# A change to a kernel

A Trainium2 kernel in Tile. Each change is traced through the code before it is run; then its result is given, and at the end why.

## The inputs

From the reference program:

~~~python
D_MODEL = 1024
BATCH = 1
SEQ = 1024
DEPTH = 1
CHUNK = 64
Q_BLOCK = 128
SB_HEADS = 8
SB_HEAD_DIM = 64
SB_WIDTH = SB_HEADS * SB_HEAD_DIM
GLA_HEADS = 4
GLA_KEY_WIDTH = D_MODEL // 2
GLA_VALUE_WIDTH = D_MODEL
GLA_DK = GLA_KEY_WIDTH // GLA_HEADS
GLA_DV = GLA_VALUE_WIDTH // GLA_HEADS
GLA_GATE_RANK = 16
GLA_GATE_TAU = 16.0
D_FF = 4 * D_MODEL
EPS = 1e-6
SPLIT_SIZES = (SB_WIDTH, SB_WIDTH, SB_WIDTH,
               GLA_KEY_WIDTH, GLA_KEY_WIDTH, GLA_VALUE_WIDTH, GLA_VALUE_WIDTH, GLA_GATE_RANK,
               D_MODEL, D_MODEL)
D_IN = 3 * SB_WIDTH + 2 * GLA_KEY_WIDTH + 2 * GLA_VALUE_WIDTH + GLA_GATE_RANK + 2 * D_MODEL
kernel_name = 'hybrid_stickbreak_gla_sqrelu_block'
_drawn_inputs = setup_inputs
def setup_inputs(seed: int = 0) -> dict:
    key = jax.random.key(seed)
    ks = jax.random.split(key, 16)
    f32 = jnp.float32
    def w(k, shape, fan_in):
        return jax.random.normal(k, shape, f32) * (fan_in ** -0.5)
    def gain(k, shape):
        return 1.0 + 0.02 * jax.random.normal(k, shape, f32)
    return {
        'x': jax.random.normal(ks[0], (BATCH, SEQ, D_MODEL), f32),
        'norm_mix': gain(ks[1], (DEPTH, D_MODEL)),
        'w_in': w(ks[2], (DEPTH, D_MODEL, D_IN), D_MODEL),
        'w_gate_up': w(ks[3], (DEPTH, GLA_GATE_RANK, GLA_KEY_WIDTH), GLA_GATE_RANK),
        'b_gate_up': 0.1 * jax.random.normal(ks[4], (DEPTH, GLA_KEY_WIDTH), f32),
        'gla_norm': gain(ks[5], (DEPTH, GLA_DV)),
        'w_proj_sb': w(ks[6], (DEPTH, SB_WIDTH, D_MODEL), SB_WIDTH),
        'w_proj_gla': w(ks[7], (DEPTH, GLA_VALUE_WIDTH, D_MODEL), GLA_VALUE_WIDTH),
        'w_out': w(ks[8], (DEPTH, D_MODEL, D_MODEL), D_MODEL),
        'norm_mlp': gain(ks[9], (DEPTH, D_MODEL)),
        'w_ff1': w(ks[10], (DEPTH, D_MODEL, D_FF), D_MODEL),
        'w_ff2': w(ks[11], (DEPTH, D_FF, D_MODEL), D_FF),
        'norm_final': gain(ks[12], (D_MODEL,)),
    }
def setup_inputs(seed=0):
    import zlib
    import numpy as np
    out = dict(_drawn_inputs(seed))
    spreads = {}
    factors = {'norm_mix': 3.29,
     'b_gate_up': 3.939,
     'gla_norm': 8.0,
     'norm_mlp': 10.855,
     'norm_final': 8.254}
    for name, (base, spread) in spreads.items():
        noise = np.random.default_rng([zlib.crc32(name.encode()), seed]).standard_normal(out[name].shape)
        drawn = base * np.exp(spread * noise) if base else spread * noise
        out[name] = __import__('jax').numpy.asarray(drawn.astype(out[name].dtype))
    for name, factor in factors.items():
        out[name] = (out[name] * factor).astype(out[name].dtype)
    return out
~~~

## The kernel

This version passes the check below. Parts that the changes do not touch are left out, as marked.

~~~python
from contextlib import ExitStack
import concourse.bass as bass
import concourse.tile as tile
from concourse import mybir
from concourse.masks import make_identity
from concourse._compat import with_exitstack
F32 = mybir.dt.float32
F32R = mybir.dt.float32r
I32 = mybir.dt.int32
AF = mybir.ActivationFunctionType
ALU = mybir.AluOpType
PSUM = bass.MemoryType.PSUM
DRAM = bass.MemoryType.DRAM
P = 128
T = 1024
D = 1024
NT = T // P
KT = D // P
HALF = 512
FF = 4096
NF = FF // P
EPS = 1e-6
SB_PAIRS = 4
SB_D = 64
G_HEADS = 4
DV = 256
RANK = 16
TAU = 16.0
LEVELS = (64, 32, 16, 8, 4, 2)
GLA_FILL = (1, 1, 0, 1, 1, 0, 1, 3)
VG_AHEAD = 1
VG_START = 2
MASK_AFTER = 4
WG_AFTER = 2
SB_GATES = (1, 2, 1)
SB_FILL = ((1, 1, 1, 1, 2, 2, 2, 2), (0, 1, 2, 1, 1, 1, 1, 1), (0, 1, 1, 1, 1, 1, 0, 1), (0, 2, 1, 2, 2, 1, 1, 1))
SBQ, SBK, SBV = 0, 512, 1024
GQ, GK, GV, GO, GL = 1536, 2048, 2560, 3584, 4608
GATE_A, GATE_B = 4624, 5648
@with_exitstack
def hybrid_block_kernel(ctx, tc, x, norm_mix, w_in, w_gate_up, b_gate_up, gla_norm, w_proj_sb, w_proj_gla,
                        w_out, norm_mlp, w_ff1, w_ff2, norm_final, out):
    nc = tc.nc
    x, out = x[0], out[0]
    w_in, w_gate_up, w_proj_sb, w_proj_gla = w_in[0], w_gate_up[0], w_proj_sb[0], w_proj_gla[0]
    w_out, w_ff1, w_ff2 = w_out[0], w_ff1[0], w_ff2[0]
    const = ctx.enter_context(tc.tile_pool(name="const", bufs=1))
    wp = ctx.enter_context(tc.tile_pool(name="wp", bufs=2))
    dram = ctx.enter_context(tc.tile_pool(name="dram", bufs=1, space=DRAM))
    small = ctx.enter_context(tc.tile_pool(name="small", bufs=4))
    nc.scalar.preload_act_table_set("natural_log_exp_and_others")
    ident = const.tile([P, P], F32, name="ident")
    make_identity(nc, ident)
    mhalf = const.tile([P, 1], F32, name="mhalf")
    nc.vector.memset(mhalf, -0.5)
    one = const.tile([P, 1], F32, name="one")
    nc.vector.memset(one, 1.0)
    mix_b = dram.tile([KT, P, T], F32, name="mix_b")
    gate_a = dram.tile([KT, P, T], F32, name="gate_a")
    gate_b = dram.tile([KT, P, T], F32, name="gate_b")
    o_gla = dram.tile([KT, P, T], F32, name="o_gla")
    o_sb = [dram.tile([P, T], F32, name=f"o_sb{p}") for p in range(SB_PAIRS)]
    x2_d = [dram.tile([P, D], F32, name=f"x2_d{tt}") for tt in range(NT)]
    def split_sb(hi, lo, src, hi_eng, lo_eng=nc.vector):
        if hi_eng is nc.scalar:
            nc.scalar.copy(out=hi, in_=src)
        else:
            hi_eng.tensor_copy(out=hi, in_=src)
        lo_eng.tensor_tensor(out=lo, in0=src, in1=hi.bitcast(F32), op=ALU.subtract)
    def load_w(shape, pieces, pool=None, tag="w", lo_eng=nc.vector, bufs=2):
        pool = pool or wp
        raw = wp.tile(shape, F32, tag="raw", name="raw", bufs=2)
        for dst, src in pieces(raw):
            nc.sync.dma_start(out=dst, in_=src)
        hi = pool.tile(shape, F32R, tag=tag + "hi", name="whi", bufs=bufs)
        lo = pool.tile(shape, F32R, tag=tag + "lo", name="wlo", bufs=bufs)
        split_sb(hi, lo, raw, nc.scalar, lo_eng)
        return hi, lo
    def load_cols(w, c0, nk=KT):
        return load_w([P, nk, P], lambda r: [(r, w[:, c0:c0 + P].rearrange("(k p) c -> p k c", p=P))])
    def load_nat(w, c0, pool=None, tag="w", lo_eng=nc.vector):
        return [load_w([P, 4, DV], lambda r: [(r, w[kh * 512:(kh + 1) * 512, c0:c0 + DV].rearrange("(k p) c -> p k c", p=P))],
                       pool=pool, tag=tag, lo_eng=lo_eng)
                for kh in range(2)]
    rstd_ins = []
    def rstd_of(ss, n):
        ms = small.tile([P, 1], F32, tag="ms", name="ms")
        if n == 1:
            nc.vector.tensor_scalar(out=ms, in0=ss, scalar1=EPS, scalar2=None, op0=ALU.add)
        else:
            nc.vector.scalar_tensor_tensor(out=ms, in0=ss[:, 0:1], scalar=EPS, in1=ss[:, 1:2], op0=ALU.add, op1=ALU.add)
        r = small.tile([P, 1], F32, tag="rstd", name="rstd")
        rstd_ins.append(nc.gpsimd.tensor_tensor(out=r, in0=ms, in1=mhalf, op=ALU.pow).ins)
        return r
    def square_sum(out, in_, ss, n):
        return nc.scalar.activation(out=out, in_=in_, func=AF.Square, scale=float(n) ** -0.5, accum_out=ss).ins
    def mm3(ps, sh, sl, mh, ml, first, last):
        nc.tensor.matmul(ps, lhsT=sh, rhs=mh, start=first, stop=False)
        nc.tensor.matmul(ps, lhsT=sh, rhs=ml, start=False, stop=False)
        nc.tensor.matmul(ps, lhsT=sl, rhs=mh, start=False, stop=last)
    big = ctx.enter_context(tc.tile_pool(name="big", bufs=1))
    def big_tiles(shape, name):
        return [tuple(big.tile(shape, F32R, tag=f"big_{t}{i}", name=f"{name}_{t}{i}") for t in ("hi", "lo")) for i in range(2)]
    ht = big_tiles([P, KT, HALF], "ht")
    ps_fill = ctx.enter_context(tc.tile_pool(name="ps_fill", bufs=2, space=PSUM))
    ps_stack = ExitStack()
    ps = ps_stack.enter_context(tc.tile_pool(name="ps", bufs=1, space=PSUM))
    def bank(shape, tag, bufs=1, name="bank"):
        return ps.tile(shape, F32, tag=tag, name=name, bufs=bufs)
    def transpose_hl(src, dst, tags, bufs=1):
        for kg in range(2):
            pt = (ps_fill if tags[kg] == "fill" else ps).tile([P, 4, P], F32, tag=tags[kg], name="pt", bufs=bufs)
            for j in range(4):
                nc.tensor.transpose(pt[:, j, :], src[kg][:, j * P:(j + 1) * P], ident)
            hi, lo = dst(kg)
            nc.scalar.copy(out=hi, in_=pt)
            nc.vector.tensor_tensor(out=lo, in0=pt, in1=hi.bitcast(F32), op=ALU.subtract)
    def proj_t(w, half):
        whi, wlo = w
        acc = ps_fill.tile([P, HALF], F32, tag="fill", name="mmt")
        hh, hl = ht[half]
        for k in range(KT):
            mm3(acc, whi[:, k, :], wlo[:, k, :], hh[:, k, :], hl[:, k, :], k == 0, k == KT - 1)
        return acc
    def proj_n(w, tt, n, ring="mm"):
        if ring == "fill":
            acc = ps_fill.tile([P, n], F32, tag="fill", name="mmn")
        else:
            acc = bank([P, n], "mm", 2, "mmn")
        sl = slice(tt % 4 * P, (tt % 4 + 1) * P)
        hh, hl = ht[tt // 4]
        per = KT // len(w)
        for k in range(KT):
            whi, wlo = w[k // per]
            mm3(acc, hh[:, k, sl], hl[:, k, sl], whi[:, k % per, :], wlo[:, k % per, :], k == 0, k == KT - 1)
        return acc
    stage = ctx.enter_context(tc.tile_pool(name="stage", bufs=2))
    fillers = []
    def fill(n=1):
        for _ in range(min(n, len(fillers))):
            fillers.pop(0)()
    def queue_unit(load, halves):
        w = []
        def half_unit(i):
            if not w:
                w.append(load())
            halves(w[0], i)
        for i in range(2):
            fillers.append(lambda i=i: half_unit(i))
    def queue_gate(c0, dst):
        def halves(w, half):
            acc = proj_t(w, half)
            raw = stage.tile([P, HALF], F32, tag="gate", name="gate", bufs=2)
            nc.scalar.copy(out=raw, in_=acc)
            nc.sync.dma_start(out=dst[:, half * HALF:(half + 1) * HALF], in_=raw)
        queue_unit(lambda: load_cols(w_in, c0), halves)
    gates = [(GATE_B + ct * P, gate_b[ct]) for ct in range(KT)] + [(GATE_A + ct * P, gate_a[ct]) for ct in range(KT)]
    gla_stack = ExitStack()
    gc = gla_stack.enter_context(tc.tile_pool(name="gc", bufs=1))
    gw = gla_stack.enter_context(tc.tile_pool(name="gw", bufs=1))
    NLEV = 7
    glow = gc.tile([96, T], F32R, name="glow")
    nc.gpsimd.memset(glow.bitcast(F32), 0.0)
    g_mix = []
    x_tiles = []
    norm_ins = dict(act=[], dve=[])
    def load_x(tt):
        halves = []
        for j in range(2):
            xt = gw.tile([P, HALF], F32, tag="lev", name="xt", bufs=NLEV)
            queue = nc.scalar if tt == 0 and j == 1 else nc.sync
            queue.dma_start(out=xt, in_=x[tt * P:(tt + 1) * P, j * HALF:(j + 1) * HALF])
            halves.append(xt)
        x_tiles.append(halves)
    def norm_in(tt):
        halves = x_tiles[tt]
        ss = small.tile([P, 2], F32, tag="ss2", name="ss2")
        for j in range(2):
            junk = gw.tile([P, HALF], F32, tag="tmp", name="junk", bufs=2)
            ins = square_sum(junk, halves[j], ss[:, j:j + 1], D)
        norm_ins["act"].append(ins)
        r = rstd_of(ss, 2)
        for j in range(2):
            ins = nc.vector.scalar_tensor_tensor(out=halves[j], in0=halves[j], scalar=r, in1=g_mix[j], op0=ALU.mult, op1=ALU.mult)
        norm_ins["dve"].append(ins.ins)
        sl = slice(tt % 4 * P, (tt % 4 + 1) * P)
        hh, hl = ht[tt // 4]
        transpose_hl(halves, lambda kg: (hh[:, kg * 4:kg * 4 + 4, sl], hl[:, kg * 4:kg * 4 + 4, sl]),
                     (("sc", "tr"), ("st", "o"))[tt % 2])
    def load_vo(h, j, lo_eng=nc.vector):
        def pieces(r):
            rows = slice(2 * j * P, 2 * (j + 1) * P)
            return [(r[:, :, i * DV:(i + 1) * DV], w_in[rows, c0 + h * DV:c0 + (h + 1) * DV].rearrange("(k p) c -> p k c", p=P))
                    for i, c0 in enumerate((GV, GO))]
        return load_w([P, 2, 2 * DV], pieces, pool=gw, tag="wvo", lo_eng=lo_eng, bufs=4)
    load_x(0)
    ones_row = gw.tile([1, P], F32, tag="ktl", name="ones_row", bufs=1)
    nc.vector.memset(ones_row, 1.0)
    for j, tag in enumerate(("qhh", "qhl")):
        g_raw = gw.tile([1, HALF], F32, tag=tag, name="g_raw", bufs=1)
        nc.scalar.dma_start(out=g_raw, in_=norm_mix[:, j * HALF:(j + 1) * HALF])
        pg = bank([P, HALF], "mm", 2, "pg")
        nc.tensor.matmul(pg, lhsT=ones_row, rhs=g_raw, start=True, stop=True)
        g = gw.tile([P, HALF], F32, tag="cs", name="g_mix", bufs=2)
        nc.vector.tensor_copy(out=g, in_=pg)
        g_mix.append(g)
    load_x(1)
    norm_in(0)
    load_x(2)
    vo = [load_vo(0, j, (nc.vector, nc.vector)[j]) for j in range(2)]
    for tt in range(1, NT):
        if tt + 2 < NT:
            load_x(tt + 2)
        norm_in(tt)
        if tt in (1, 2):
            vo.append(load_vo(0, tt + 1, nc.gpsimd))
    with tc.issue_after(norm_ins["act"][WG_AFTER]):
        bias_g = gc.tile([P, G_HEADS], F32, name="bias_g")
        nc.scalar.dma_start(out=bias_g, in_=b_gate_up[0].rearrange("(h p) -> p h", p=P))
        gain = gc.tile([P, 2], F32, name="gain")
        nc.scalar.dma_start(out=gain, in_=gla_norm[0].rearrange("(j p) -> p j", p=P))
        wg_raw = gw.tile([96, 512], F32, tag="lev", name="wg_raw", bufs=NLEV)
        nc.gpsimd.memset(wg_raw, 0.0)
        for b0 in (0, 32, 64):
            nc.scalar.dma_start(out=wg_raw[b0:b0 + RANK, :], in_=w_gate_up)
    with tc.issue_after(norm_ins["dve"][WG_AFTER]):
        wg = gc.tile([96, 512], F32R, name="wg")
# ... lines 228 to 230 left out
    with tc.issue_after(rstd_ins[MASK_AFTER]):
        for H in (32, 16, 8, 4, 2, 1):
            nb = 64 // H
            mf = gw.tile([P, nb, H], F32, tag="on", name="mf", bufs=2)
# ... lines 235 to 239 left out
            mi = gc.tile([P, nb, H], I32, name=f"mask{H}")
            nc.vector.tensor_copy(out=mi, in_=mf)
            masks[H] = mi
        ones = gc.tile([P, P], F32R, name="ones")
        nc.gpsimd.memset(ones.bitcast(F32), 1.0)
    keep = gc.tile([P, 4, P], F32, name="keep")
    nc.gpsimd.memset(keep, 1.0)
    nc.gpsimd.memset(keep[:, :, 0:1], 0.0)
    wl_raw = gw.tile([P, KT, RANK], F32, tag="on", name="wl_raw", bufs=2)
    nc.scalar.dma_start(out=wl_raw, in_=w_in[:, GL:GL + RANK].rearrange("(k p) c -> p k c", p=P))
    wl = gw.tile([P, KT, 48], F32R, tag="lev", name="wl", bufs=NLEV)
    nc.gpsimd.memset(wl.bitcast(F32), 0.0)
    split_sb(wl[:, :, 0:RANK], wl[:, :, 32:48], wl_raw, nc.vector)
    def queue_gla_qk(h):
        res = [[None, None], [None, None]]
        def q_half(w, half):
            q1 = gw.tile([P, 4, 192], F32, tag="q1", name="q1", bufs=2)
            acc = proj_t(w, half)
            nc.scalar.mul(out=q1[:, :, 64:192], in_=acc.rearrange("p (c t) -> p c t", t=P), mul=float(P) ** -0.5)
            res[half][0] = q1
        def k_half(w, half):
            kT = gw.tile([P, 4, P], F32, tag="kT", name="kT", bufs=2)
            acc = proj_t(w, half)
            nc.scalar.copy(out=flat(kT), in_=acc)
            res[half][1] = kT
        n = len(fillers)
        queue_unit(lambda: load_cols(w_in, GQ + h * P), q_half)
        queue_unit(lambda: load_cols(w_in, GK + h * P), k_half)
        fillers[n:n + 4] = [fillers[n + i] for i in (0, 2, 1, 3)]
        return res
    def flat(ap):
        return ap.rearrange("p c t -> p (c t)")
    def gla_pre(h, half, q1, kT):
        qv = q1[:, :, 64:192]
        cs = gw.tile([P, 4, P], F32, tag="cs", name="cs", bufs=2)
# ... lines 275 to 277 left out
        ab = gw.tile([P, HALF], F32, tag="tmp", name="ab", bufs=2)
# ... lines 279 to 281 left out
        la = gw.tile([P, HALF], F32, tag="la", name="la", bufs=1)
# ... lines 283 to 285 left out
        def fac(out, in_):
            nc.scalar.activation(out=out, in_=in_, func=AF.Exp, scale=1.0 / TAU)
# ... lines 288 to 292 left out
        e0 = gw.tile([P, 4, P], F32, tag="tmp", name="e0", bufs=2)
        fac(e0, cs)
        dec = gw.tile([P, 4], F32, tag="dec", name="dec", bufs=2)
        nc.vector.tensor_copy(out=dec, in_=e0[:, :, P - 1])
        nc.vector.tensor_tensor(out=e0, in0=e0, in1=qv, op=ALU.mult)
        qh_hi = gw.tile([P, 4, P], F32R, tag="qhh", name="qh_hi", bufs=1)
        qh_lo = gw.tile([P, 4, P], F32R, tag="qhl", name="qh_lo", bufs=1)
        split_sb(qh_hi, qh_lo, e0, nc.scalar)
        kh = gw.tile([P, 4, P], F32, tag="tmp", name="kh", bufs=2)
# ... lines 302 to 304 left out
        kt_hi = gw.tile([P, 4, P], F32R, tag="kth", name="kt_hi", bufs=1)
        kt_lo = gw.tile([P, 4, P], F32R, tag="ktl", name="kt_lo", bufs=1)
# ... lines 307 to 312 left out
        for H in LEVELS:
            L = gw.tile([P, 4, P], F32, tag="lev", name=f"lev{H}", bufs=NLEV)
            def blk(ap):
                return ap.rearrange("p c (b two i) -> p c b two i", two=2, i=H)
            def side(ap, r):
                return blk(ap)[:, :, :, r, :]
            def merged(ap, r):
                return flat(ap).rearrange("p (b two i) -> p b two i", two=2, i=H)[:, :, r, :]
# ... lines 321 to 328 left out
        near_hi = gw.tile([P, 4, 192], F32R, tag="nrh", name="near_hi", bufs=1)
        near_lo = gw.tile([P, 4, 192], F32R, tag="nrl", name="near_lo", bufs=1)
# ... lines 331 to 333 left out
    def gla_vg(c, w):
        both = proj_n(w, c, 2 * DV)
        acc, psg = both[:, 0:DV], both[:, DV:2 * DV]
        v_hi = gw.tile([P, DV], F32R, tag="vhi", name="v_hi", bufs=3)
        v_lo = gw.tile([P, DV], F32R, tag="vlo", name="v_lo", bufs=3)
        nc.scalar.copy(out=v_hi, in_=acc)
        nc.vector.tensor_tensor(out=v_lo, in0=acc, in1=v_hi.bitcast(F32), op=ALU.subtract)
        sg = gw.tile([P, DV], F32, tag="silu", name="sg", bufs=3)
# ... lines 342 to 348 left out
    def gla_core(h, c, pre, vg):
# ... lines 350 to 362 left out
        sT = gw.tile([P, P], F32, tag="sT", name="sT", bufs=2)
# ... lines 364 to 369 left out
        s_hi = gw.tile([P, P], F32R, tag="shi", name="s_hi", bufs=2)
        s_lo = gw.tile([P, P], F32R, tag="slo", name="s_lo", bufs=2)
# ... lines 372 to 377 left out
        if c < NT - 1:
            mm3(pk, kt_hi[:, j, :], kt_lo[:, j, :], v_hi, v_lo, True, True)
            sn = gw.tile([P, DV], F32, tag="state", name="sn", bufs=2)
# ... lines 381 to 385 left out
            n_hi = gw.tile([P, DV], F32R, tag="sthi", name="n_hi", bufs=2)
            n_lo = gw.tile([P, DV], F32R, tag="stlo", name="n_lo", bufs=2)
            split_sb(n_hi, n_lo, sn, nc.scalar)
            carry["state"] = (sn, n_hi, n_lo)
        on = gw.tile([P, DV], F32, tag="on", name="on", bufs=2)
        ss = small.tile([P, 1], F32, tag="ss", name="ss")
# ... lines 392 to 399 left out
        if c % 2 == 1:
            ot = gw.tile([P, 2, 256], F32, tag="ot", name="ot", bufs=2)
# ... lines 402 to 406 left out
    qk = queue_gla_qk(0)
    vgs = [gla_vg(c, vo) for c in range(VG_START)]
    fill(2)
    for half in range(2):
        sl = slice(half * HALF, (half + 1) * HALF)
        acc = bank([P, HALF], "mm", 2, "pgl")
        for k in range(KT):
            nc.tensor.matmul(acc[0:48, :], lhsT=wl[:, k, :], rhs=ht[half][0][:, k, :], start=k == 0, stop=False)
            nc.tensor.matmul(acc[0:48, :], lhsT=wl[:, k, :], rhs=ht[half][1][:, k, :], start=False, stop=k == KT - 1)
        gl = gw.tile([P, HALF], F32, tag="la", name="gl", bufs=1)
        nc.scalar.copy(out=gl[0:RANK, :], in_=acc[32:48, :])
        nc.vector.tensor_tensor(out=gl[0:RANK, :], in0=acc[0:RANK, :], in1=gl[0:RANK, :], op=ALU.add)
        nc.scalar.copy(out=glow[0:RANK, sl], in_=gl[0:RANK, :])
        nc.scalar.copy(out=glow[32:32 + RANK, sl], in_=gl[0:RANK, :])
        nc.vector.tensor_tensor(out=glow[64:64 + RANK, sl], in0=gl[0:RANK, :], in1=glow[0:RANK, sl].bitcast(F32),
                                op=ALU.subtract)
    pre = gla_pre(0, 0, *qk[0])
    fill(2)
    n_gate = 0
    n_vg = VG_START
    for h in range(G_HEADS):
        nxt = None
        if h + 1 < G_HEADS:
            nxt = queue_gla_qk(h + 1)
        while len(fillers) < sum(GLA_FILL):
            queue_gate(*gates[n_gate])
            n_gate += 1
        pre1 = None
        for c in range(NT):
            gla_core(h, c, pre if c < 4 else pre1, vgs.pop(0))
            while n_vg < min(h * NT + c + 1 + VG_AHEAD, G_HEADS * NT):
                if n_vg % NT == 0:
                    vo = [load_vo(n_vg // NT, j) for j in range(4)]
                vgs.append(gla_vg(n_vg % NT, vo))
                n_vg += 1
            fill(GLA_FILL[c])
            if c == 1:
                pre1 = gla_pre(h, 1, *qk[1])
            if c == 5 and nxt:
                pre_n = gla_pre(h + 1, 0, *nxt[0])
        if nxt:
            qk, pre = nxt, pre_n
    fill(len(fillers))
    gla_stack.close()
    ps_stack.close()
    sb_stack = ExitStack()
    sp = sb_stack.enter_context(tc.tile_pool(name="sp", bufs=1))
    ps = sb_stack.enter_context(tc.tile_pool(name="ps_sb", bufs=1, space=PSUM))
    rows = (slice(0, 64), slice(64, 128))
    def queue_sb_values(res):
        w = []
        SPARE = ("qs0", "qs1", "ks0", "ks1", "kl0", "kl1")
        def load(j):
            if j == 0:
                return load_w([P, 2, 2 * DV], lambda r: [(r, sb_value_rows(j))])
            raw = wp.tile([P, 2, 2 * DV], F32, tag="raw", name="raw", bufs=2)
            nc.sync.dma_start(out=raw, in_=sb_value_rows(j))
            hi = sp.tile([P, 2, 2 * DV], F32R, tag=SPARE[j - 1], name="whi", bufs=2)
            lo = sp.tile([P, 2, 2 * DV], F32R, tag=SPARE[j + 2], name="wlo", bufs=2)
            split_sb(hi, lo, raw, nc.scalar)
            return hi, lo
        def sb_value_rows(j):
            return w_in[2 * j * P:2 * (j + 1) * P, SBV:SBV + 2 * DV].rearrange("(k p) c -> p k c", p=P)
        def value(tt):
            if not w:
                w.extend(load(j) for j in range(4))
            acc = proj_n(w, tt, 2 * DV, "fill")
            v2 = sp.tile([P, 8, 2, SB_D], F32R, tag="v2", name="v2", bufs=8)
            src = acc.rearrange("p (h d) -> p h d", d=SB_D)
            nc.scalar.copy(out=v2[:, :, 0, :], in_=src)
            nc.vector.tensor_tensor(out=v2[:, :, 1, :], in0=src, in1=v2[:, :, 0, :].bitcast(F32), op=ALU.subtract)
            res.append(v2)
        return [lambda tt=tt: value(tt) for tt in range(NT)]
    def queue_sb_qk(p):
        qs, ks, kl = [], [], []
        def q_half(w, half):
            if not qs:
                qs.extend(sp.tile([P, T], F32R, tag=f"qs{e}", name="qs", bufs=2) for e in range(2))
            sl = slice(half * HALF, (half + 1) * HALF)
            acc = proj_t(w, half)
            for e in range(2):
                me, other = rows[e], rows[1 - e]
                nc.scalar.copy(out=qs[e][me, sl], in_=acc[me, :])
                nc.vector.tensor_tensor(out=qs[e][other, sl], in0=acc[me, :], in1=qs[e][me, sl].bitcast(F32),
                                        op=ALU.subtract)
        def k_half(w, half):
            if not ks:
                ks.extend(sp.tile([P, T], F32R, tag=f"ks{e}", name="ks", bufs=2) for e in range(2))
                kl.extend(sp.tile([P, T], F32R, tag=f"kl{e}", name="kl", bufs=2) for e in range(2))
                for e in range(2):
                    nc.gpsimd.memset(kl[e][rows[1 - e], :].bitcast(F32), 0.0)
            sl = slice(half * HALF, (half + 1) * HALF)
            acc = proj_t(w, half)
            for e in range(2):
                me, other = rows[e], rows[1 - e]
                nc.scalar.copy(out=ks[e][me, sl], in_=acc[me, :])
                nc.scalar.copy(out=ks[e][other, sl], in_=acc[me, :])
                nc.vector.tensor_tensor(out=kl[e][me, sl], in0=acc[me, :], in1=ks[e][me, sl].bitcast(F32),
                                        op=ALU.subtract)
        queue_unit(lambda: load_cols(w_in, SBQ + p * P), q_half)
        queue_unit(lambda: load_cols(w_in, SBK + p * P), k_half)
        return qs, ks, kl
    o_raw = [None]
    def sb_step(p, tp, e, qk, vs):
        qs, ks, kl = qk
        po = bank([P, 256], "o", 2, "poa")
        if e == 0:
            o_raw[0] = sp.tile([P, 256], F32, tag="oraw", name="oraw", bufs=2)
        oraw = o_raw[0]
        ws = []
        for i in range(2):
            ti = 2 * tp + i
            n = (ti + 1) * P
            width = T - (1 - i) * P
            beta = sp.tile([P, width], F32, tag=f"beta{i}", name="beta", bufs=2)
            fail = sp.tile([P, width], F32, tag=f"fail{i}", name="fail", bufs=1)
            tsl = slice(ti * P, (ti + 1) * P)
            for s0 in range(0, n, HALF):
                m = min(HALF, n - s0)
                pz = bank([P, HALF], "sc", 2, "pz")
                nc.tensor.matmul(pz[:, :m], lhsT=qs[e][:, tsl], rhs=ks[e][:, s0:s0 + m], start=True, stop=False)
                nc.tensor.matmul(pz[:, :m], lhsT=qs[e][:, tsl], rhs=kl[e][:, s0:s0 + m], start=False, stop=True)
                nc.scalar.activation(out=beta[:, s0:s0 + m], in_=pz[:, :m], func=AF.Sigmoid, scale=SB_D ** -0.5)
                nc.scalar.activation(out=fail[:, s0:s0 + m], in_=pz[:, :m], func=AF.Sigmoid, scale=-(SB_D ** -0.5))
            dsl = slice(ti * P, n)
            nc.gpsimd.affine_select(out=beta[:, dsl], in_=beta[:, dsl], pattern=[[-1, P]], compare_op=ALU.is_gt,
                                    fill=0.0, base=0, channel_multiplier=1)
            nc.gpsimd.affine_select(out=fail[:, dsl], in_=fail[:, dsl], pattern=[[-1, P]], compare_op=ALU.is_gt,
                                    fill=1.0, base=0, channel_multiplier=1)
            nc.vector.tensor_tensor_scan(out=fail[:, 1:n][:, ::-1], data0=fail[:, 1:n][:, ::-1],
                                         data1=fail[:, 1:n][:, ::-1], initial=1.0, op0=ALU.mult, op1=ALU.bypass)
            nc.vector.tensor_tensor(out=beta[:, 0:n - 1], in0=beta[:, 0:n - 1], in1=fail[:, 1:n], op=ALU.mult)
            ws.append(beta)
        nblk = 2 * tp + 2
        for j0 in range(0, nblk, 2):
            pt = bank([P, 2, 2, P], "tr", 2, "ptw")
            w_hi = sp.tile([P, 2, 2, P], F32R, tag="w_hi", name="w_hi", bufs=2)
            w_lo = sp.tile([P, 2, 2, P], F32R, tag="w_lo", name="w_lo", bufs=2)
            last = j0 + 2 == nblk
            todo = [(jj, i) for jj in range(2) for i in range(2) if not (j0 + jj == 2 * tp + 1 and i == 0)]
            for jj, i in todo:
                nc.tensor.transpose(pt[:, jj, i, :], ws[i][:, (j0 + jj) * P:(j0 + jj + 1) * P], ident)
            parts = [(0, slice(0, 2)), (1, slice(1, 2))] if last else [(slice(0, 2), slice(0, 2))]
            for a, b in parts:
                nc.scalar.copy(out=w_hi[:, a, b, :], in_=pt[:, a, b, :])
                nc.vector.tensor_tensor(out=w_lo[:, a, b, :], in0=pt[:, a, b, :], in1=w_hi[:, a, b, :].bitcast(F32),
                                        op=ALU.subtract)
            for jj in range(2):
                j = j0 + jj
                hd = 2 * p + e
                vst = vs[j][:, hd].rearrange("p a d -> p (a d)")
                b = 1 if j == 2 * tp + 1 else 0
                dst = po[:, b * P:]
                nc.tensor.matmul(dst, lhsT=vst, rhs=w_hi[:, jj, b:, :].rearrange("p a t -> p (a t)"),
                                 start=j == 0, stop=False)
                nc.tensor.matmul(dst, lhsT=vst, rhs=w_lo[:, jj, b:, :].rearrange("p a t -> p (a t)"),
                                 start=False, stop=j == nblk - 1)
        me, other = rows[e], rows[1 - e]
        nc.scalar.copy(out=oraw[me, :], in_=po[other, :])
        nc.vector.tensor_tensor(out=oraw[me, :], in0=po[me, :], in1=oraw[me, :], op=ALU.add)
        if e == 1:
            nc.sync.dma_start(out=o_sb[p][:, tp * 256:(tp + 1) * 256], in_=oraw)
    def sb_core(p, qk, vs, n_must):
        order = range(NT // 2) if p == 0 else reversed(range(NT // 2))
        steps = [(tp, e) for tp in order for e in range(2)]
        given = 0
        for (tp, e), n in zip(steps, SB_FILL[p]):
            sb_step(p, tp, e, qk, vs)
            fill(n)
            given += n
        fill(n_must - given)
    vals = []
    qk = queue_sb_qk(0)
    fillers.extend(queue_sb_values(vals))
    fill(6)
    values = fillers[:]
    left = gates[n_gate:]
    for p in range(SB_PAIRS - 1):
        tail = fillers[:] if p else []
        fillers[:] = values if p == 0 else []
        nxt = queue_sb_qk(p + 1)
        n_must = len(fillers)
        fillers.extend(tail)
        for _ in range(min(SB_GATES[p], len(left) - 2)):
            queue_gate(*left.pop(0))
        sb_core(p, qk, vals, n_must)
        qk = nxt
    n = len(fillers)
    while left:
        queue_gate(*left.pop(0))
    late = fillers[:n] + [f for i in range(2) for f in fillers[n + i::2]]
    bt = []
    def load_b(half):
        bt.append(tuple(big.tile([P, KT, HALF], F32R, tag=f"big_{t}{half}", name=f"bt_{t}{half}") for t in ("hi", "lo")))
        for k in range(0, KT, 2):
            raw = wp.tile([P, 2, HALF], F32, tag="raw", name="raw", bufs=2)
            nc.sync.dma_start(out=raw, in_=o_gla[k:k + 2, :, half * HALF:(half + 1) * HALF].rearrange("k p t -> p k t"))
            split_sb(bt[half][0][:, k:k + 2, :], bt[half][1][:, k:k + 2, :], raw, nc.scalar)
    def queue_b(ct):
        def halves(w, half):
            if len(bt) <= half:
                load_b(half)
            sl = slice(half * HALF, (half + 1) * HALF)
            sg = stage.tile([P, HALF], F32, tag="gate", name="sg", bufs=2)
            nc.sync.dma_start(out=sg, in_=gate_b[ct][:, sl])
            nc.scalar.activation(out=sg, in_=sg, func=AF.Sigmoid)
            acc = ps_fill.tile([P, HALF], F32, tag="fill", name="pb")
            bh, bl = bt[half]
            for k in range(KT):
                mm3(acc, w[0][:, k, :], w[1][:, k, :], bh[:, k, :], bl[:, k, :], k == 0, k == KT - 1)
            nc.vector.tensor_tensor(out=sg, in0=acc, in1=sg, op=ALU.mult)
            nc.sync.dma_start(out=mix_b[ct][:, sl], in_=sg)
        queue_unit(lambda: load_cols(w_proj_gla, ct * P), halves)
    fillers.clear()
    for ct in range(KT):
        queue_b(ct)
    for i in range(0, len(fillers), 4):
        fillers[i:i + 4] = [fillers[i + j] for j in (0, 2, 1, 3)]
    fillers[:0] = late
    sb_core(SB_PAIRS - 1, qk, vals, 0)
    sb_stack.close()
    xlow = ctx.enter_context(tc.tile_pool(name="xlow", bufs=1))
    ps = ctx.enter_context(tc.tile_pool(name="ps2", bufs=1, space=PSUM))
    wo_stack = ExitStack()
    wo_pool = wo_stack.enter_context(tc.tile_pool(name="wo_pool", bufs=1, side="right"))
    wo = []
    def load_wo(pool, k):
        raw = wp.tile([P, D], F32, tag="raw", name="raw", bufs=2)
        load = nc.sync.dma_start(out=raw, in_=w_out[k * P:(k + 1) * P, :]).ins
        hi, lo = (pool.tile([P, D], F32R, name=f"wo_{t}{k}") for t in ("hi", "lo"))
        split_sb(hi, lo, raw, nc.scalar)
        wo.append((hi, lo))
        return load
    mixt = big_tiles([P, 4, KT, P], "mixt")
    with tc.tile_pool(name="ap", bufs=1) as ap:
        oa_hi = ap.tile([P, SB_PAIRS, T], F32R, name="oa_hi")
        oa_lo = ap.tile([P, SB_PAIRS, T], F32R, name="oa_lo")
        for k in range(SB_PAIRS):
            fill(len(fillers) - 2 if k == 0 else 1)
            raw = wp.tile([P, T], F32, tag="raw", name="raw", bufs=2)
            nc.sync.dma_start(out=raw, in_=o_sb[k])
            split_sb(oa_hi[:, k, :], oa_lo[:, k, :], raw, nc.scalar)
        fill(len(fillers))
        for ct in range(KT):
            if 1 < ct < 6:
                load_wo(wo_pool, ct - 2)
            whi, wlo = load_cols(w_proj_sb, ct * P, nk=4)
            for half in range(2):
                sl = slice(half * HALF, (half + 1) * HALF)
                ma = ap.tile([P, HALF], F32, tag="ma", name="ma", bufs=3)
                mb = ap.tile([P, HALF], F32, tag="mb", name="mb", bufs=3)
                nc.sync.dma_start(out=ma, in_=gate_a[ct][:, sl])
                nc.scalar.activation(out=ma, in_=ma, func=AF.Sigmoid)
                nc.sync.dma_start(out=mb, in_=mix_b[ct][:, sl])
                acc = bank([P, HALF], "mm", 4, "pa")
                for k in range(SB_PAIRS):
                    mm3(acc, whi[:, k, :], wlo[:, k, :], oa_hi[:, k, sl], oa_lo[:, k, sl], k == 0, k == SB_PAIRS - 1)
                nc.vector.tensor_tensor(out=ma, in0=acc, in1=ma, op=ALU.mult)
                nc.vector.tensor_tensor(out=ma, in0=ma, in1=mb, op=ALU.add)
                hi, lo = (m[:, :, ct, :] for m in mixt[half])
                m3 = ma.rearrange("p (a t) -> p a t", t=P)
                split_sb(hi, lo, m3, nc.scalar)
    x2 = []
    col_halves = (slice(0, HALF), slice(HALF, D))
    c_lo, c_hi = col_halves
    def load_x2(tt):
        x2.append(xlow.tile([P, D], F32, tag=f"x{tt % 4}", name=f"x2_{tt}"))
        return nc.sync.dma_start(out=x2[tt], in_=x[tt * P:(tt + 1) * P, :])
    def load_g(src):
        g = []
        for sl in col_halves:
            g.append(stage.tile([P, HALF], F32, tag="gate", name="g_row", bufs=2))
            nc.sync.dma_start(out=g[-1], in_=src[sl].partition_broadcast(P))
        return g
    def add(out, in0, in1, eng=nc.vector):
        eng.tensor_tensor(out=out, in0=in0, in1=in1, op=ALU.add)
    def sub(out, in0, in1, eng=nc.vector):
        eng.tensor_tensor(out=out, in0=in0, in1=in1, op=ALU.subtract)
    def bank4(n, name):
        pool = ps_fill if n % 2 else ps
        return pool.tile([P, HALF], F32, tag="fill" if n % 2 else "tr", name=name, bufs=2)
    fp = ctx.enter_context(tc.tile_pool(name="fp", bufs=1))
    hp_stack = ExitStack()
    hp = hp_stack.enter_context(tc.tile_pool(name="hp", bufs=1))
    def fp_half(tag, bufs=2):
        return fp.tile([P, HALF], F32, tag=tag, name=tag, bufs=bufs)
    def norm_tiles(tt):
        if tt >= 6:
            hn = xlow.tile([P, D], F32, tag=f"x{tt - 6}", name="hn_low")
            return [hn[:, sl] for sl in col_halves]
        if tt in (2, 3):
            return [fp_half("a21"), fp_half("s1")]
        hn = hp.tile([P, D], F32, tag="hn", name="hn", bufs=4)
        return [hn[:, sl] for sl in col_halves]
    wo_pool = wo_stack.enter_context(tc.tile_pool(name="wo_pool2", bufs=1, side="right"))
    for k in range(4, KT):
        last_load = load_wo(wo_pool, k)
    with tc.issue_after(last_load):
        for tt in range(4):
            load_x2(tt)
        g_mlp = load_g(norm_mlp[0])
    hns = []
    parts = []
    for t2 in range(NT // 2):
        accs = []
        todo = [(tt, ch) for tt in (2 * t2, 2 * t2 + 1) for ch in range(2)]
        for tt, ch in todo:
            accs.append(bank([P, HALF], "mm", 4, "pw"))
        order = [(k, i) for k in range(KT) for i in range(4)] if t2 == 0 else [(k, i) for i in range(4) for k in range(KT)]
        for k, i in order:
            tt, ch = todo[i]
            mh, ml = mixt[tt // 4]
            sl = col_halves[ch]
            mm3(accs[i], mh[:, tt % 4, k, :], ml[:, tt % 4, k, :], wo[k][0][:, sl], wo[k][1][:, sl], k == 0, k == KT - 1)
        for tt in (2 * t2, 2 * t2 + 1):
            sums = small.tile([P, 2], F32, tag="ss2", name="sums")
            hn = norm_tiles(tt)
            for ch, sl in enumerate(col_halves):
                acc = accs[(tt % 2) * 2 + ch]
                add(x2[tt][:, sl], acc, x2[tt][:, sl])
                last_square = square_sum(hn[ch], x2[tt][:, sl], sums[:, ch:ch + 1], D)
            last_store = nc.sync.dma_start(out=x2_d[tt], in_=x2[tt]).ins
            if tt == 4:
                hold = (last_square, last_store)
            r = rstd_of(sums, 2)
            for ch, sl in enumerate(col_halves):
                nc.vector.scalar_tensor_tensor(out=hn[ch], in0=x2[tt][:, sl], scalar=r, in1=g_mlp[ch],
                                               op0=ALU.mult, op1=ALU.mult)
            hns.append(hn)
            if tt < 4:
                load_x2(tt + 4)
        if t2 == 1:
            ha, hb = (big.tile([P, 4, KT, P], F32R, tag=f"big_{t}0", name=f"h2t_{t}") for t in ("hi", "lo"))
            for tt in range(4):
                transpose_hl(hns[tt],
                             lambda kg: (ha[:, tt, kg * 4:kg * 4 + 4, :], hb[:, tt, kg * 4:kg * 4 + 4, :]), ("tr", "fill"), 2)
        for tt in range(2 * t2, 2 * t2 + 2):
            if tt < 4:
                continue
            h0, h1 = hns[tt - 4], hns[tt]
            st = hp.tile([P, HALF], F32, tag="st", name="st", bufs=2) if tt < 6 else fp_half("s2")
            sub(h0[0], h0[0], h1[0])
            sub(st, h1[1], h0[0])
            add(h1[0], h1[0], h1[1])
            sub(h0[1], h0[1], st)
            parts.append((st, h0[0], h1[0], h1[1], h0[1]))
    wo_stack.close()
    sop_stack = ExitStack()
    sop = sop_stack.enter_context(tc.tile_pool(name="sop", bufs=1, side="right"))
    sbig = [big.tile([P, 2, 4, 4, P], F32R, tag=f"big_{t}1", name=f"s_{t}") for t in ("hi", "lo")]
    s_ops = [tuple(b[:, i] for b in sbig) for i in range(2)]
    s_ops += [tuple(sop.tile([P, 4, 4, P], F32R, name=f"s_{t}{i}") for t in ("hi", "lo")) for i in range(2, 5)]
    n_tr = 0
    def transpose_part(j, o):
        nonlocal n_tr
        pt = bank4(n_tr, "pt").rearrange("p (k c) -> p k c", c=P)
        n_tr += 1
        for k in range(4):
            nc.tensor.transpose(pt[:, k, :], parts[j][o][:, k * P:(k + 1) * P], ident)
        hi, lo = (t[:, j] for t in s_ops[o])
        nc.scalar.copy(out=hi, in_=pt)
        sub(lo, pt, hi.bitcast(F32))
    def op_k(o):
        if o == "A11":
            return lambda k: (ha[:, :, k, :], hb[:, :, k, :])
        if o == "A12":
            return lambda k: (ha[:, :, 4 + k, :], hb[:, :, 4 + k, :])
        return lambda k: tuple(t[:, :, k, :] for t in s_ops[("S2", "S3", "S1", "A22", "S4").index(o)])
    n_pr = 0
    def product_steps(w, o):
        acc = bank([P, HALF], "mm", 4, "pq")
        mv = op_k(o)
        for k in range(4):
            (wh, wl_), (mh, ml) = (t[:, k, :] for t in w), mv(k)
            for i, (st_, mv_) in enumerate(((wh, mh), (wh, ml), (wl_, mh))):
                nc.tensor.matmul(acc, lhsT=st_, rhs=mv_, start=k == 0 and i == 0, stop=k == 3 and i == 2)
                yield acc
    def product(w, o):
        nonlocal n_pr, n_tr
        if n_pr % 2:
            acc = bank4(n_tr, "pq")
# ... lines 788 to 798 left out
    def ring(shape, dtype, kind):
        i = kind == "raw"
        pool = pools2[n_st[i] % len(pools2)]
        if kind != "whi":
            n_st[i] += 1
        return pool.tile(shape, dtype, tag=kind, name=kind, bufs=2)
    def pair(srcs):
        whi = ring([P, 2, 4, P], F32R, "whi")
        wlo = ring([P, 2, 4, P], F32R, "wlo")
        if srcs[0].shape[1] == 2:
            split_sb(whi, wlo, srcs[0], nc.scalar)
        else:
            for i, src in enumerate(srcs):
                split_sb(whi[:, i], wlo[:, i], src, nc.scalar)
        return [(whi[:, i], wlo[:, i]) for i in range(2)]
    aops = {o: dram.tile([NF // 2, P, HALF], F32, name=f"aop_{o}") for o in ("A11", "A12", "A22", "S1", "S2", "S3", "S4")}
    n_low = 0
    def low_tile(shape, name):
        nonlocal n_low
        n_low += 1
        return xlow.tile(shape, F32, tag=f"x{(n_low + 1) % 4}", name=name)
    def ff1_first(g, w):
        c = low_tile([P, 2, HALF], "c11")
        nc.scalar.copy(out=c[:, 1], in_=product(w[0], "A11"))
        add(c[:, 0], product(w[1], "A12"), c[:, 1])
        return c
    lead = []
    def lead_weights(g):
        raw = wp.tile([P, 2, 4, P], F32, tag="raw", name="raw", bufs=2)
        nc.sync.dma_start(out=raw, in_=w_ff1[:, g * 2 * P:(g * 2 + 1) * P].rearrange("(h k p) c -> p h k c", p=P, h=2))
        return pair((raw,))
# ... lines 830 to 842 left out
    def temp(tag, shape=(P, HALF)):
        return sop.tile(list(shape), F32, tag=tag, name=tag)
    def ff1_prep(g):
        raw = []
# ... lines 847 to 861 left out
    def ff1(g, w1, wt, tb, b22):
        def relu_sq(c):
            nc.vector.scalar_tensor_tensor(out=c, in0=c, scalar=0.0, in1=c, op0=ALU.max, op1=ALU.mult)
        def store(o, c):
            nc.sync.dma_start(out=aops[o][g], in_=c)
# ... lines 867 to 881 left out
        else:
            a12, a22 = (stage.tile([P, HALF], F32, tag="gate", name="c2", bufs=2) for _ in range(2))
# ... lines 884 to 904 left out
    LEAD = 4
    with tc.issue_after(hold[0]), tc.issue_after(hold[1]):
        steps = lead_steps()
        with tc.manual_schedule(engines={mybir.EngineType.PE}):
            for n in range(20):
                if n == 10:
                    hp_stack.close()
                    pools2.append(ctx.enter_context(tc.tile_pool(name="s2", bufs=1)))
# ... lines 913 to 922 left out
    r3_stack = ctx.enter_context(tc.tile_pool(name="r3", bufs=1, side="right"))
    xf = ctx.enter_context(tc.tile_pool(name="xf", bufs=1))
    def resident(name, pool, tags):
        return [pool.tile([P, 8, HALF], F32, tag=t, name=f"{name}{i}") for i, t in enumerate(tags)]
    def load_b(out, kk, dd, k):
        f = 2 * k + kk
        nc.sync.dma_start(out=out, in_=w_ff2[f * P:(f + 1) * P, col_halves[dd]])
    NK = NF // 2
    TAIL = 3
    n_ring = 0
    def product2(n, o, b_of, tail=False):
        nonlocal n_ring
        accs = [bank([P, HALF], "mm", 4, "pp") if n % 2 == 0 else bank4(i, "pp") for i in range(4)]
        held = []
        for k in range(NK):
            pool = pools2[n_ring % 2]
            n_ring += 1
            raw = pool.tile([P, 2, HALF], F32, tag="raw", name="raw", bufs=2)
# ... lines 941 to 943 left out
            hi = pool.tile([P, 2, HALF], F32R, tag="whi", name="whi", bufs=2)
            lo = pool.tile([P, 2, HALF], F32R, tag="wlo", name="wlo", bufs=2)
# ... lines 946 to 961 left out
    def streamed(kk, dd):
        return lambda k, raw: load_b(raw, kk, dd, k)
# ... lines 964 to 966 left out
    def at(r, k):
        return r[k // 8][:, k % 8]
    def b11(k, raw):
        load_b(at(r1, k), 0, 0, k)
        return at(r1, k)
    def t1(k, raw):
        load_b(at(r2, k), 0, 1, k)
        sub(at(r1, k), at(r2, k), at(r1, k))
        return at(r1, k)
    def t2(k, raw):
        load_b(at(r3, k), 1, 1, k)
        sub(at(r1, k), at(r3, k), at(r1, k))
        return at(r1, k)
    def t3(k, raw):
        sub(at(r2, k), at(r3, k), at(r2, k))
        return at(r2, k)
    def t4(k, raw):
        load_b(raw, 1, 0, k)
        sub(at(r1, k), raw, at(r1, k))
        return at(r1, k)
    u = [fp_half(t) for t in ("a21", "s1") for _ in range(2)]
    v = xf.tile([P, 4, HALF], F32, name="v")
    xh = xf.tile([P, 4, D], F32, name="x3_0")
    x3 = [xh[:, i] for i in range(4)]
    def load_x3(tt):
        nc.sync.dma_start(out=x3[tt], in_=x2_d[tt])
    def b11x(k, raw):
        if k % 4 == 3:
            load_x3(k // 4)
        return b11(k, raw)
    def t3x(k, raw):
        if k % 4 == 0:
            tt = 4 + k // 4
            x3.append(low_tile([P, D], f"x3_{tt}"))
            load_x3(tt)
        return t3(k, raw)
# ... lines 1003 to 1025 left out
    def finish(tt, acc, ch):
        xt = x3[tt]
        tsl = slice(tt * P, (tt + 1) * P)
        sums = small.tile([P, 2], F32, tag="ss2", name="sums")
# ... lines 1030 to 1046 left out
_INS = ['x', 'norm_mix', 'w_in', 'w_gate_up', 'b_gate_up', 'gla_norm', 'w_proj_sb', 'w_proj_gla', 'w_out',
        'norm_mlp', 'w_ff1', 'w_ff2', 'norm_final']
_OUTS = [((1, 1024, 1024), 'float32')]
def kernel(**inputs):
# ... lines 1051 to 1057 left out
    for name in _INS:
        a = _np.ascontiguousarray(inputs[name])
        arrays[f"in_{name}_dram"] = a
        args.append(nc.dram_tensor(f"in_{name}_dram", a.shape, _mybir.dt.from_np(a.dtype), kind="ExternalInput").ap())
    for i, (shape, dtype) in enumerate(_OUTS):
        dt = _mybir.dt.from_np(_np.dtype(dtype))
        args.append(nc.dram_tensor(f"out_{i}_dram", shape, dt, kind="ExternalOutput").ap())
# ... lines 1065 to 1069 left out
~~~

## The check

Each version is built for the chip and then run in the instruction-level simulator with its race detector on. The run must end, and the outputs must be finite and agree with the reference within bounds. A version can fail by a data race, a semaphore race, a deadlock, NaN or inf, wrong values, a read of memory that it has not written, or a refusal by the build. The simulator fills memory that was never written with NaN and refuses most reads of bytes that still belong to an earlier tile. Tile gives a tile its slot at its first write; tiles of one tag take their slots in the order in which the code first writes them, while other ready work may be reordered; a deadlock over slots is found when the kernel is built.

## Change 1, to the kernel above

~~~diff
--- before.py
+++ after.py
@@ -32,8 +32,8 @@
 VG_START = 2
 MASK_AFTER = 4
 WG_AFTER = 2
-SB_GATES = (1, 2, 1)
-SB_FILL = ((1, 1, 1, 1, 2, 2, 2, 2), (0, 1, 2, 1, 1, 1, 1, 1), (0, 1, 1, 1, 1, 1, 0, 1), (0, 2, 1, 2, 2, 1, 1, 1))
+SB_GATES = (0, 1, 1)
+SB_FILL = ((1, 1, 1, 1, 2, 1, 1, 2), (0, 1, 1, 1, 1, 1, 0, 1), (0, 1, 1, 1, 1, 1, 0, 1), (0, 2, 2, 2, 3, 1, 1, 1))
 SBQ, SBK, SBV = 0, 512, 1024
 GQ, GK, GV, GO, GL = 1536, 2048, 2560, 3584, 4608
 GATE_A, GATE_B = 4624, 5648
~~~

### Trace

1. The diff has one hunk with two constants.
 - `SB_GATES`: (1, 2, 1) becomes (0, 1, 1). It sets how many gate units are queued in passes p = 0, 1, 2 of `sb_core`. Tags involved: wp `raw`, `whi`, `wlo`; ps_fill `fill`; stage `gate`.
 - `SB_FILL`: rows 0, 1 and 3 change, row 2 stays. It sets how many fillers run after each `sb_step`. The new sums are 10, 6, 6, 12; the old ones were 12, 8, 6, 10.

2. Gates left after the GLA part. `qk = queue_gla_qk(0)` queues 4 units, which two `fill(2)` calls drain. `sum(GLA_FILL)` is 8. Heads 0, 1 and 2 each queue 4 units for the next head plus 2 gates (4 units); head 3 queues 4 gates. So n_gate = 2+2+2+4 = 10, and `left = gates[n_gate:]` holds 6.

3. Pass p = 0. `fill(6)` runs four qk units and values 0 and 1, so `values` holds 6. With `queue_sb_qk(1)`, n_must = 10, and no gates are added. Row 0 gives 10, so `fill(n_must - given)` is fill(0). Do the values arrive before use? After steps 0 and 1, v2 and v3 exist, and tp=1 reads them. After steps 2 and 3, v4 and v5 exist for tp=2. Step 4 fills 2, giving v6 and v7, before tp=3. The next four units are qk(1), complete after step 7. `vst = vs[j][:, hd]` therefore never indexes a missing entry.

4. Are the spare slots in order? Value weights j=1..3 take the second buffers of `qs0` to `kl1`; value(7) is their last reader. The first qk(1) unit runs at step 5, later than value(7), so its tiles can take those slots.

5. Pass p = 1: 4 qk units, then min(1, 6-2) = 1 gate, 6 fillers; row 1 sums to 6. `left` is 5. Pass p = 2: 4 qk units and min(1, 3) = 1 gate, 6 fillers; row 2 sums to 6. `left` is 4. Both passes finish their next q and k, and `tail` is empty each time.

6. Before p = 3: n = 0, and `while left` queues 4 gates, 8 units. The old constants 1+2+1 left only 2 gates. The order comes from `[f for i in range(2) for f in fillers[n + i::2]]`: g0h0, g1h0, g2h0, g3h0, g0h1, g1h1, g2h1, g3h1. Every first half now precedes every second half.

7. Does that order fit the weight slots? `half_unit` loads once, under `if not w`, and the second half reuses `w[0]`. `load_cols` goes to `load_w` with `bufs=2`, so `whi` and `wlo` have two slots each. With the old two gates, g0 and g1 held both until g0h1 and g1h1, and then the queue_b weights followed. With four gates, g0h0 takes slot 0 and g1h0 takes slot 1. g2h0 needs a third `whi`: its first write, `nc.scalar.copy(out=hi, in_=src)`, waits for W0 or W1 to be released. W0's last reader is the `mm3` series of g0h1, and W1's is g1h1.

8. Could g0h1 be moved ahead, since W0 and `ht[1]` are ready? Its output is `acc = ps_fill.tile([P, HALF], F32, tag="fill", name="mmt")`. Tiles of that tag get their first writes in code order. In that order g2h0's acc and g3h0's acc come before g0h1's. g2h0's acc is first written by a matmul reading W2, which has no slot. So W2 waits for W0's release, W0's release waits for g0h1's matmuls, those wait for the first write of g2h0's acc, and that waits for W2. g1h1 lies behind the same tag order, so slot 1 offers no exit. The chain is a cycle.

9. Can any printed line break the cycle? Row 3 starts 0, 2, 2: g0h0 and g1h0 run after step 1, then g2h0 and g3h0 after step 2; the remaining units come later. No second half of g0 or g1 is called before g2h0. The guard `min(SB_GATES[p], len(left) - 2)` only keeps at least two gates back; it sets no upper bound.

10. Remaining places: `raw` in wp can be loaded for g2, and the `gate` stage tiles of g0 and g1 drain through their DMAs, so neither loosens the cycle. Row 3's sum of 12 against 8+16 queued units leaves 12 fillers for the later `fill(len(fillers) - 2 ...)`, which is in bounds. No shape or operand changes. The omitted lines lie in functions that do not alter this queue.

11. Weighing: value order and qk completeness hold, while four late gates with all first halves first need four live weight pairs in two slots. This holds on every schedule, because it rests on slot counts and tag order. The forecast is a slot deadlock found when the kernel is built.

Verdict before the run: it deadlocks (chance of passing: 4 in 100).

### Result

The version deadlocked.

~~~text
DeadlockException: Deadlock detected!
Tile raw_8283 (needed by I-8284, InstDMACopy from kernel.py::74) is waiting for a slot of tag 'raw' (without tag= or offset=, a tile's tag is its name) of pool 'wp' (bufs=2); all of that tag's slots are held by raw_7966, raw_8000.
Tile whi_7968 (needed by I-7970, InstTensorCopy from kernel.py::66) is waiting for a slot of tag 'whi' (without tag= or offset=, a tile's tag is its name) of pool 'wp' (bufs=2); all of that tag's slots are held by whi_7820, whi_7854.
Tile ma_9106 (needed by I-9108, InstDMACopy from kernel.py::658) is waiting for a slot of tag 'ma' (without tag= or offset=, a tile's tag is its name) of pool 'ap' (bufs=3); all of that tag's slots are held by ma_9034, ma_9056, ma_9084.
If the tiles on a line above must be live at the same time, raise bufs= for their tag or give some of them another tag.
  line 1065, in kernel: with _tile.TileContext(nc, schedule_with_timeline_sim=True) as tc:
~~~

## Trying a fix

Steps 7 and 8 found it: `whi_7968`, gate 2's weights, waits while `whi_7820` and `whi_7854`, gates 0 and 1, hold both slots (`bufs=2`). `raw_7966` and `raw_8000` are gates 2 and 3, stuck behind; `raw_8283` and `ma_9106` follow. `late` must finish each pair first.

~~~diff
--- before.py
+++ after.py
@@ -595,5 +595,5 @@
     while left:
         queue_gate(*left.pop(0))
-    late = fillers[:n] + [f for i in range(2) for f in fillers[n + i::2]]
+    late = fillers[:n] + [f for m in range(n, len(fillers), 4) for i in range(2) for f in fillers[m + i:m + 4:2]]
     bt = []
     def load_b(half):
~~~

The eight late units become g0h0, g1h0, g0h1, g1h1, then the same for g2 and g3, so at most two weight pairs are live. Units and both constants stay. First halves of g2 and g3 now read `ht[0]` later, but still before `load_b` reuses its tag. The `queue_b` units are already paired. Row 3 runs 12 of 24 units, leaving 12 for later fills. A second hidden fault seems unlikely. Chance of passing: 93 in 100.

The patched version passed the check.

The pass bears out that pairing the late gates removes the cycle, so the patch cures the fault, though it was not run on a chip. Both changed constants stay. It gives up having all four first halves, the last readers of `ht[0]`, ahead of the second halves. By the same count, `SB_GATES` summing to 4 would leave two late gates, which two slots carry; that was not run, and it would take back part of the change.

## Why change 1 failed

The deciding rule is the one stated under "The check": tiles of one tag are first written in code order, so a second half cannot overtake a first half that waits for its weights, and the two-slot limit is set by `bufs=2` in `load_w`. Before the change exactly two gates were late: the slice then gave first, first, second, second, which two slots carry.

On a chip. The build stops while the instructions are being ordered, so no program exists and nothing reaches a chip.

The trace in hindsight. The forecast of a slot deadlock was right. Step 7 decided it, with four late gates against two slots, and step 8 closed the cycle through the `fill` tag, an edge that the message does not name and the stated rule supplies. Recounted: 6 gates left, 4 of them late, row sums 10, 6, 6 and 12, value order in pass 0, and 24 units less 12 all hold. The pass of the patched version, with both constants kept, shows that the shifted gate and fill counts were not themselves a fault. The remark of step 10 on omitted lines could not be read from the print, since some of them, such as lines 228 to 230, stand in the kernel body and not in a helper function; the verdict did not rest on it.

To carry over. When a change alters how many two-half units reach an interleaving slice, list the resulting order and count the most weight pairs live at any one point of it against the tag's `bufs`.
